# A change to a kernel

A Trainium2 kernel in raw Bass. Each change is traced through the code before it is run; then its result is given, and at the end why.

## The inputs

From the reference program:

~~~python
D_MODEL = 1024
BATCH = 1
SEQ = 1024
DEPTH = 2
N_MIXERS = 2
N_SWA_LAYERS = (DEPTH + 1) // 2
N_DIFF_LAYERS = DEPTH // 2
HEAD_DIM = 64
QBLK = 128
SWA_HEADS = D_MODEL // HEAD_DIM
SWA_KV_HEADS = SWA_HEADS // 4
SWA_GROUP = SWA_HEADS // SWA_KV_HEADS
WINDOW = 128
KBLK = QBLK + 2 * WINDOW
SWA_QKV_WIDTH = (SWA_HEADS + 2 * SWA_KV_HEADS) * HEAD_DIM
DIFF_HEADS = D_MODEL // (2 * HEAD_DIM)
DIFF_VDIM = 2 * HEAD_DIM
DIFF_QKV_WIDTH = 2 * DIFF_HEADS * HEAD_DIM * 2 + DIFF_HEADS * DIFF_VDIM
N_GROUPS = 4
EXPERTS_PER_GROUP = 8
N_EXPERTS = N_GROUPS * EXPERTS_PER_GROUP
TOP_K = 2
D_EXPERT = D_MODEL // 2
MOE_BLK = 128
NORM_EPS = 1e-6
SUBLN_EPS = 1e-5
kernel_name = "hybrid_swa_diffattn_hmoe_encoder"
_drawn_inputs = setup_inputs
def setup_inputs(seed: int = 0) -> dict:
    key = jax.random.key(seed)
    ks = jax.random.split(key, 20)
    f32 = jnp.float32
    nrm = lambda k, shape, scale: jax.random.normal(k, shape, f32) * scale
    return {
        "x": jax.random.normal(ks[0], (BATCH, SEQ, D_MODEL), f32),
        "norm_mix": 1.0 + nrm(ks[1], (DEPTH, D_MODEL), 0.02),
        "norm_ffn": 1.0 + nrm(ks[2], (DEPTH, D_MODEL), 0.02),
        "swa_w_qkv": nrm(ks[3], (N_SWA_LAYERS, D_MODEL, SWA_QKV_WIDTH), D_MODEL ** -0.5),
        "swa_w_o": nrm(ks[4], (N_SWA_LAYERS, SWA_HEADS * HEAD_DIM, D_MODEL), (SWA_HEADS * HEAD_DIM) ** -0.5),
        "swa_sink": nrm(ks[5], (N_SWA_LAYERS, SWA_HEADS), 0.5),
        "diff_w_qkv": nrm(ks[6], (N_DIFF_LAYERS, D_MODEL, DIFF_QKV_WIDTH), D_MODEL ** -0.5),
        "diff_w_o": nrm(ks[7], (N_DIFF_LAYERS, DIFF_HEADS * DIFF_VDIM, D_MODEL), (DIFF_HEADS * DIFF_VDIM) ** -0.5),
        "diff_lambda": nrm(ks[8], (N_DIFF_LAYERS, 4, HEAD_DIM), 0.1),
        "diff_subln": 1.0 + nrm(ks[9], (N_DIFF_LAYERS, DIFF_VDIM), 0.02),
        "moe_w_group": nrm(ks[10], (DEPTH, D_MODEL, N_GROUPS), D_MODEL ** -0.5),
        "moe_b_group": nrm(ks[11], (DEPTH, N_GROUPS), 0.01),
        "moe_w_router": nrm(ks[12], (DEPTH, D_MODEL, N_EXPERTS), D_MODEL ** -0.5),
        "moe_b_router": nrm(ks[13], (DEPTH, N_EXPERTS), 0.01),
        "moe_w_gate": nrm(ks[14], (DEPTH, N_EXPERTS, D_MODEL, D_EXPERT), D_MODEL ** -0.5),
        "moe_w_up": nrm(ks[15], (DEPTH, N_EXPERTS, D_MODEL, D_EXPERT), D_MODEL ** -0.5),
        "moe_w_down": nrm(ks[16], (DEPTH, N_EXPERTS, D_EXPERT, D_MODEL), D_EXPERT ** -0.5),
        "final_norm": 1.0 + nrm(ks[17], (D_MODEL,), 0.02),
    }
def setup_inputs(seed=0):
    import zlib
    import numpy as np
    out = dict(_drawn_inputs(seed))
    spreads = {}
    factors = {}
    for name, (base, spread) in spreads.items():
        noise = np.random.default_rng([zlib.crc32(name.encode()), seed]).standard_normal(out[name].shape)
        drawn = base * np.exp(spread * noise) if base else spread * noise
        out[name] = jnp.asarray(drawn.astype(out[name].dtype))
    for name, factor in factors.items():
        out[name] = (out[name] * factor).astype(out[name].dtype)
    return out
~~~

## The kernel

This version passes the check below. Parts that the changes do not touch are left out, as marked.

~~~python
import math
from contextlib import ExitStack
import concourse.bass as bass
from concourse import mybir
F32 = mybir.dt.float32
F32R = mybir.dt.float32r
I32 = mybir.dt.int32
ALU = mybir.AluOpType
ACT = mybir.ActivationFunctionType
AX = mybir.AxisListType.X
P = 128
T = 1024
D = 1024
NT = T // P
KD = D // P
HALF = 512
HEAD = 64
Q_SCALE = HEAD ** -0.5
NORM_EPS = 1e-6
SUBLN_EPS = 1e-5
MASKED = -1e30
HALVES = (slice(0, 64), slice(64, 128))
GROUPS = 4
PER_GROUP = 8
EXPERTS = GROUPS * PER_GROUP
HIDDEN = 512
KH = HIDDEN // P
TOP_K = 2
CAP = 96
SPARE = T * TOP_K // CAP
ROWS = EXPERTS + SPARE
COLS = ROWS + 2
STEPS = T // CAP
PIECE = KD * HIDDEN // 2
EARLY = 4
# ... lines 36 to 40 left out
        instruction.then_inc(self.sem, 1)
        self.eng.wait_ge(self.sem, self.base + self.n)
def wait_count(eng, sem, count):
    if not (isinstance(count, int) and count == 0):
        eng.wait_ge(sem, count)
def wait_apart(eng, sem, count, passed):
    eng.wait_ge(sem, count)
    eng.sem_inc(passed, 1)
class Trunk:
    def __init__(self, nc, stack):
        self.nc, self.stack, self.used = nc, stack, []
    def sem(self, name):
        handle = self.nc.alloc_semaphore(name=name)
        self.used.append(handle)
        return handle
    def lasting_sem(self, name):
        return self.nc.alloc_semaphore(name=name)
    def clear_semaphores(self):
        numbers = sorted(h.num for h in self.used)
        spans = []
        for n in numbers:
            if spans and spans[-1][1] == n:
                spans[-1][1] = n + 1
            else:
                spans.append([n, n + 1])
        with self.nc.Block() as block:
            @block.gpsimd
            def _(pool):
                for a, b in spans:
                    pool.sem_clear(range(a, b))
        for h in self.used:
            self.nc.release_semaphore(h)
        self.used = []
def setup(t):
    nc = t.nc
    keep = t.stack.enter_context
    t.x = keep(nc.sbuf_tensor("x_res", [P, NT, D], F32))
    t.ident = keep(nc.sbuf_tensor("ident", [P, P], F32))
    t.zero_col = keep(nc.sbuf_tensor("zero_col", [P, 1], F32))
    t.eps_col = keep(nc.sbuf_tensor("eps_col", [P, 1], F32))
    t.weight = keep(nc.sbuf_tensor("choice_weight", [P, 2, NT], F32))
    t.router = Router(t, keep)
    t.out_slot = keep(nc.sbuf_tensor("choice_slot", [P, 2 * NT], I32))
    t.shared = keep(nc.sbuf_tensor("shared", [P, 3 * 4 * 3 * P], F32))
    t.first_back = [t.shared[:, i * D:(i + 1) * D] for i in range(EARLY)]
    t.first_gathered = [t.lasting_sem(f"first_back_{i}") for i in range(EARLY)]
    t.first_count = [0] * EARLY
    made = t.sem("const_made")
    with nc.Block() as block:
        @block.gpsimd
        def _(pool):
            pool.memset(t.ident[:, :], 0.0).then_inc(made, 1)
            pool.memset(t.zero_col[:, :], 0.0)
            pool.memset(t.eps_col[:, :], NORM_EPS)
            pool.wait_ge(made, 1)
            pool.affine_select(out=t.ident[:, :], in_=t.ident[:, :], compare_op=ALU.not_equal, fill=1.0,
                               base=0, pattern=[[-1, P]], channel_multiplier=1).then_inc(made, 1)
class Router:
    def __init__(self, t, keep):
        sb = lambda what, *shape: keep(t.nc.sbuf_tensor(f"router_{what}", [P, *shape], F32))
        self.w, self.b, self.gain = sb("w", KD, GROUPS + EXPERTS), sb("b", GROUPS + EXPERTS), sb("gain", KD)
        self.loaded = t.lasting_sem("router_loaded")
    def load(self, sp, args, i):
        cut = GROUPS
        by_block = lambda a: a.rearrange("(k p) n -> p k n", p=P)
        sp.dma_start(self.w[:, :, 0:cut], by_block(args["moe_w_group"][i])).then_inc(self.loaded, 16)
        sp.dma_start(self.w[:, :, cut:], by_block(args["moe_w_router"][i])).then_inc(self.loaded, 16)
        sp.dma_start(self.b[:, 0:cut], args["moe_b_group"][i].unsqueeze(0).broadcast_to((P, GROUPS))).then_inc(self.loaded, 16)
        sp.dma_start(self.b[:, cut:], args["moe_b_router"][i].unsqueeze(0).broadcast_to((P, EXPERTS))).then_inc(self.loaded, 16)
        sp.dma_start(self.gain[:, :], args["norm_ffn"][i].rearrange("(k p) -> p k", p=P),
                     allow_slow_non_contiguous=True).then_inc(self.loaded, 16)
class Resident:
    def complete(self, eng, tt):
        pass
    def add(self, dve, tt):
        pass
# ... lines 117 to 263 left out
class Projections:
    COLS = 3 * P
# ... lines 266 to 278 left out
    def sync(self, sp, steps):
        self.norm.sync_free(sp)
        with sp.Fori(1, steps) as step:
            sp.wait_ge(self.lo_done, 3 * step)
            self.load(sp, step)
# ... lines 284 to 366 left out
def windowed_attention(t, gain, w_qkv, w_o, sink, x_rows, args):
    nc = t.nc
    KV = 4
    QH = 4
    NQ = KV * QH
    WIN = 3 * P
    blocks = [(max(i - 1, 0), min(i + 1, NT - 1)) for i in range(NT)]
    tiles = [b - a + 1 for a, b in blocks]
    before = [sum(tiles[:i]) for i in range(NT)]
    TILES = sum(tiles)
    with ExitStack() as ctx:
        sb = lambda *a: ctx.enter_context(nc.sbuf_tensor(*a))
        S = ctx.enter_context(nc.psum_tensor("a0_S", [P, 4, HALF], F32))
        TO = ctx.enter_context(nc.psum_tensor("a0_TO", [P, 4, HALF], F32))
        TB, O = TO[:, 0:2, :], TO[:, 2:4, :]
# ... lines 382 to 391 left out
        sinks = sb("a0_sinks", [P, NQ], F32)
        sink4 = sb("a0_sink4", [P, QH], F32)
        top4 = sb("a0_top4", [P, 2, QH], F32)
        neg4 = sb("a0_neg4", [P, 2, QH], F32)
        snk4 = sb("a0_snk4", [P, 2, QH], F32)
        sum4 = sb("a0_sum4", [P, 2, QH], F32)
        exs4 = sb("a0_exs4", [P, 2, QH], F32)
        inv4 = sb("a0_inv4", [P, 2, QH], F32)
        oT = t.x[:, :, :].rearrange("p a (k n) -> p a k n", k=KD)
        projections = Projections(t, "a0", w_qkv, lambda g: ((g * (QH * HEAD), QH * HEAD), (NQ * HEAD + g * HEAD, HEAD),
                                                             ((NQ + KV) * HEAD + g * HEAD, HEAD)),
                                  norm, probs[:, 0:2, :, :].rearrange("p a b c -> p (a b c)"), sb,
                                  ((0, 0), (1, 0), (2, 0), (0, 1), (1, 1), (2, 1)))
        out_proj = OutProjection(t, "a0o", w_o, x_rows, projections, KV, S)
        zero_rows = norm.gain_b[0:CAP, :]
        sink_loaded = t.sem("a0_sink_loaded")
        projected = lambda o: S[:, o, :] if o < 4 else O[:, o - 4, :]
        proj_done, hi_ready, parts_ready = projections.done, t.sem("a0_hi_ready"), t.sem("a0_parts_ready")
        v_turned, v_rows_ready = t.sem("a0_v_turned"), t.sem("a0_v_rows_ready")
        scores, scores_seen, biased = t.sem("a0_scores"), t.sem("a0_scores_seen"), t.sem("a0_biased")
        stats, exp_done, probs_ready = t.sem("a0_stats"), t.sem("a0_exp_done"), t.sem("a0_probs_ready")
        p_turned, pT_ready = t.sem("a0_p_turned"), t.sem("a0_pT_ready")
        pv_done, oT_ready = t.sem("a0_pv_done"), t.sem("a0_oT_ready")
        spare_zeroed = t.sem("spare_zeroed")
        dve_own, prep, zeroed, iota_done = t.sem("a0_dve_own"), t.sem("a0_prep"), t.sem("a0_zeroed"), t.sem("a0_iota")
        with nc.Block() as block:
            @block.sync
            def _(sp):
                norm.sync_load(sp)
                norm.source.load(sp)
                sp.dma_start(sinks[:, :], sink.broadcast_to((P, NQ))).then_inc(sink_loaded, 16)
                projections.load(sp, 0)
                projections.sync(sp, KV)
                sp.wait_ge(zeroed, 1)
                spare_rows = t.dram[1].rearrange("(r c) n -> r c n", c=CAP)[EXPERTS:ROWS]
                sp.dma_start(spare_rows.rearrange("r c n -> c r n"), zero_rows.unsqueeze(1)
                             .broadcast_to((CAP, SPARE, D))).then_inc(spare_zeroed, 16)
                out_proj.sync(sp)
                t.router.load(sp, args, 0)
                sp.wait_ge(spare_zeroed, 16)
            @block.gpsimd
            def _(pool):
                pool.iota(dist[:, :].bitcast(I32), pattern=[[-1, WIN]], base=P, channel_multiplier=1).then_inc(iota_done, 1)
                pool.wait_ge(norm.hn_ready, NT)
                pool.memset(zero_rows, 0.0).then_inc(zeroed, 1)
                for k in range(KD):
                    out_proj.low_weights(pool, k)
            @block.scalar
            def _(act):
                norm.scalar(act, [lambda j=j: projections.high_part(act, 0, j) for j in range(3)])
                def group(g, last_group):
# ... lines 443 to 467 left out
                    for i in range(NT):
# ... lines 469 to 479 left out
                        if i == 3 and not last_group:
                            projections.high_part(act, g + 1, 2)
                with act.Fori(0, KV - 1) as g:
                    group(g, False)
                group(KV - 1, True)
                for tt in range(NT):
                    act.wait_ge(oT_ready, (KV - 1) * NT + tt + 1)
# ... lines 487 to 492 left out
            def _(dve):
# ... lines 494 to 505 left out
                OWN = 4 + 5 * NT
# ... lines 507 to 514 left out
                def group(g, last_group):
                    own = Step(dve, dve_own, OWN * g)
                    own(dve.tensor_copy(sink4[:, :], sinks[:, bass.ds(g * QH, QH)]))
                    def value_rows(b):
                        dve.wait_ge(v_turned, 2 * g + b + 1)
                        source = TB[:, b, :].rearrange("p (a c) -> p a c", c=P)[:, :, HEAD:P]
                        for copy in range(2):
                            last = dve.tensor_copy(v_rows[:, 4 * b:4 * b + 4, copy, :], source)
                        last.then_inc(v_rows_ready, 1)
                    def masked_scores(i):
                        n = 8 * g + i
# ... lines 526 to 590 left out
                    assert own.n == OWN
                with dve.Fori(0, KV - 1) as g:
                    group(g, False)
                group(KV - 1, True)
                for tt in range(NT):
                    if 1 < tt + 1 < NT:
# ... lines 597 to 599 left out
            def _(pe):
                def group(g, first_group):
                    def value_rows(b):
                        pe.wait_ge(hi_ready, 6 * g + 3 + 3 * b)
                        for a in range(4):
                            last = pe.transpose(TB[:, b, a * P:(a + 1) * P], kvT[:, (4 * b + a) * P:(4 * b + a + 1) * P],
                                                t.ident[:, :])
                        last.then_inc(v_turned, 1)
                    def head_scores(i):
                        n = 8 * g + i
                        a, b = blocks[i]
                        if i == 0:
                            pe.wait_ge(parts_ready, 6 * g + 4)
                        if i == 3:
                            pe.wait_ge(parts_ready, 6 * g + 6)
                        for h in range(QH):
                            if i >= 1:
                                pe.wait_ge(biased, 4 * (n - 1) + h + 1)
                            for k_part in (k_hi, k_lo):
                                last = pe.matmul(S[:, h, 0:tiles[i] * P], q_parts[:, h, i * P:(i + 1) * P],
                                                 k_part[:, a * P:(b + 1) * P], start=(k_part is k_hi), stop=(k_part is k_lo))
                            last.then_inc(scores, 1)
# ... lines 622 to 647 left out
                    for o in range(6):
# ... lines 649 to 652 left out
                        if o == 4:
                            head_scores(0)
                            value_rows(0)
                    head_scores(1)
                    value_rows(1)
                    for i in range(NT):
                        if i + 2 < NT:
                            head_scores(i + 2)
                        if i == 0:
                            pe.wait_ge(v_rows_ready, 2 * g + 2)
                        product(i)
                group(0, True)
                with pe.Fori(1, KV) as g:
                    group(g, False)
                for tt in range(NT):
                    out_proj.tensor(pe, tt)
def route(t, name, gain, layer, moe):
    nc = t.nc
    NL = GROUPS + EXPERTS
    PAD = EXPERTS // 2
    PARTS = ((0, NT // 2), (NT // 2, NT))
    with ExitStack() as ctx:
        sb = lambda *a: ctx.enter_context(nc.sbuf_tensor(*a))
        ps = lambda *a: ctx.enter_context(nc.psum_tensor(*a))
# ... lines 677 to 709 left out
        seen = v("seen", NT, EXPERTS)
        code = v("code", 2, NT)
        hot = v("hot", 2, NT * EXPERTS)
        hots = sb(f"{name}_hots", [P, NT + 1, EXPERTS], F32R)
        diff, ex, den = v("diff", NT), v("ex", NT), v("den", NT)
        pick = v("pick", 2, NT * EXPERTS)
        place, extra0, more = v("place", 2 * NT), v("extra0", 2 * NT), v("more", 2 * NT)
        over = v("over", EXPERTS * STEPS)
        runs, first = v("runs", 2, PAD + EXPERTS), v("first", EXPERTS)
        stepped = v("stepped", 2 * NT * STEPS)
        expert, row, slot_of_row = (v(what, 2 * NT) for what in ("expert", "row", "slot_of_row"))
        owner_cmp, owner = v("owner_cmp", EXPERTS), v("owner", 1)
        steps_of = v("steps_of", STEPS)
        s = lambda what: t.sem(f"{name}_{what}")
        made, fixed = s("made"), s("fixed")
        gain_loaded, squared, rms_ready, inverted, rows_ready = (s(n) for n in
                                                                 ("gain_loaded", "squared", "rms", "inverted", "rows_ready"))
        x_turned, xT_ready, logits_done, lT_ready, lg_done = (s(n) for n in
                                                              ("x_turned", "xT_ready", "logits_done", "lT_ready", "lg_done"))
        w_scaled = s("w_scaled")
        rows_stored = [s(f"rows_stored_{i}") for i in range(BUFS)]
        own_s, act_in, act_out = s("own"), s("act_in"), s("act_out")
        owners_counted, owners_turned = s("owners_counted"), s("owners_turned")
        hot_ready, counted, slots_hot, tabled = s("hot_ready"), s("counted"), s("slots_hot"), s("tabled")
        table_ready = s("table_ready")
        with nc.Block() as block:
            @block.sync
            def _(sp):
                sp.dma_start(gain_b[:, :], gain.broadcast_to((P, D))).then_inc(gain_loaded, 16)
                for piece in range(2):
                    moe.load(sp, 0, piece, 0)
                for tt in range(NT):
                    sp.wait_ge(rows_ready, tt + 1)
                    sp.dma_start(moe.hn_rows[tt * P:(tt + 1) * P, :], hn[:, tt % BUFS, :]).then_inc(rows_stored[tt % BUFS], 16)
                for w in range(1, 3):
                    for piece in range(2):
                        moe.load(sp, w, piece, 0)
                for stored in rows_stored:
                    sp.wait_ge(stored, 16 * NT // BUFS)
            @block.gpsimd
            def _(pool):
                pool.memset(ones[:, :], 1.0).then_inc(made, 1)
                pool.iota(count_i[:, :], pattern=[[1, CAP]], base=0, channel_multiplier=0).then_inc(made, 1)
                pool.iota(at_i[:, :], pattern=[[0, 1]], base=0, channel_multiplier=1).then_inc(made, 1)
                pool.iota(tile_i[:, :, :], pattern=[[0, 2], [1, NT]], base=0, channel_multiplier=0).then_inc(made, 1)
                pool.wait_ge(made, 1)
                pool.affine_select(out=below[:, :], in_=ones[:, :], compare_op=ALU.is_gt, fill=0.0, base=0,
                                   pattern=[[1, P]], channel_multiplier=-1).then_inc(made, 1)
                for stored in rows_stored:
                    pool.wait_ge(stored, 16 * NT // BUFS)
                pool.wait_ge(table_ready, 1)
                moe.gather(pool, moe.table[:, 0:1])
            @block.scalar
            def _(act):
                def logits_out(part):
                    a, b = PARTS[part]
                    act.wait_ge(logits_done, b)
                    act.copy(lT[:, a * P:b * P], L_ps[0:NL, part, :]).then_inc(lT_ready, 1)
                for tt in range(NT):
                    if tt:
                        act.wait_ge(squared, tt)
                    act.activation(junk[:, :], t.x[:, tt, :], ACT.Square, bias=t.zero_col[:, :],
                                   accum_out=ssq[:, tt:tt + 1]).then_inc(squared, 1)
                    if tt == PARTS[1][0] + 1:
                        logits_out(0)
                    act.wait_ge(x_turned, tt + 1)
                    if tt >= 2:
                        act.wait_ge(logits_done, tt - 1)
                    act.copy(xT[:, tt % 2, :, :], turned(tt)).then_inc(xT_ready, 1)
                    act.wait_ge(squared, tt + 1)
                    act.activation(rms[:, tt:tt + 1], ssq[:, tt:tt + 1], ACT.Sqrt, bias=t.eps_col[:, :],
                                   scale=1.0 / D).then_inc(rms_ready, 1)
                logits_out(1)
                act.wait_ge(act_in, 2)
                act.activation(gd[:, :, :], gd[:, :, :], ACT.Exp, bias=t.zero_col[:, :]).then_inc(act_out, 1)
                act.wait_ge(act_in, 3)
                act.activation(ex[:, :], diff[:, :], ACT.Exp, bias=t.zero_col[:, :]).then_inc(act_out, 1)
                for w in range(2):
                    for piece in range(2):
                        act.wait_ge(moe.raw_loaded[w][piece], 16)
                        moe.high_part(act, w, piece)
            @block.tensor
            def _(pe):
# ... lines 793 to 842 left out
                pe.wait_ge(owners_counted, 1)
                pe.matmul(owner_ps, owner[:, :], t.ident[:, :], start=True, stop=True).then_inc(owners_turned, 1)
            @block.vector
            def _(dve):
# ... lines 847 to 977 left out
def differential_attention(t, gain, w_qkv, w_o, lam, subln, lambda_init, x_rows, args):
    nc = t.nc
    HEADS = 8
    VD = 2 * HEAD
    QK = HEADS * 2 * HEAD
    SPAN = 2 * T - P
    with ExitStack() as ctx:
        sb = lambda *a: ctx.enter_context(nc.sbuf_tensor(*a))
        S = ctx.enter_context(nc.psum_tensor("a1_S", [P, 4, HALF], F32))
        TO = ctx.enter_context(nc.psum_tensor("a1_TO", [P, 4, HALF], F32))
        TB, O = TO[:, 0:2, :], TO[:, 2:4, :]
# ... lines 989 to 998 left out
        vT = mixT[:, 1, :]
        lam_b = t.shared[:, 4 * T:4 * T + 4 * HEAD].rearrange("p (a b) -> p a b", b=HEAD)
        lam_2 = t.shared[:, 4 * T + 4 * HEAD:4 * T + 6 * HEAD].rearrange("p (a b) -> p a b", b=HEAD)
        rest = 4 * T + 6 * HEAD
        lam_s = sb("a1_lam_s", [P, 2], F32)
        lam_neg = sb("a1_lam_neg", [P, 1], F32)
        sub_g = sb("a1_sub_g", [P, 1], F32)
        top2, neg2, sum2 = (t.shared[:, rest + 4 * i:rest + 4 * i + 4].rearrange("p (a b) -> p a b", b=2) for i in range(3))
        inv2 = t.shared[:, rest + 12:rest + 20].rearrange("p (a b) -> p a b", b=2)
        ratio = sb("a1_ratio", [P, 2], F32)
        o_ss, o_rms, o_rstd = (lam_b[:, i, :].rearrange("p (a b) -> p a b", b=HEADS) for i in range(3))
        projections = Projections(t, "a1", w_qkv, lambda h: ((h * P, P), (QK + h * P, P), (2 * QK + h * P, P)), norm,
                                  mix[:, 0:3, :].rearrange("p a b -> p (a b)"), sb,
                                  ((0, 0), (1, 0), (0, 1), (1, 1), (2, 0), (2, 1)))
        out_proj = OutProjection(t, "a1o", w_o, x_rows, projections, HEADS, S)
        lam_loaded, x_stored = t.sem("a1_lam_loaded"), t.sem("a1_x_stored")
        projected = lambda o: S[:, o, :] if o < 4 else O[:, o - 4, :]
        proj_done, hi_ready, parts_ready = projections.done, t.sem("a1_hi_ready"), t.sem("a1_parts_ready")
        vT_ready, v_turned, v_rows_ready = (t.sem(f"a1_{n}") for n in ("vT_ready", "v_turned", "v_rows_ready"))
        scores, scores_seen, biased = t.sem("a1_scores"), t.sem("a1_scores_seen"), t.sem("a1_biased")
        stats, exp_done, mixed_ready = t.sem("a1_stats"), t.sem("a1_exp_done"), t.sem("a1_mixed_ready")
        m_turned, mixT_ready, pv_done, o_ready = t.sem("a1_m_turned"), t.sem("a1_mixT_ready"), t.sem("a1_pv_done"), t.sem("a1_o_ready")
        dve_own, prep, iota_done = t.sem("a1_dve_own"), t.sem("a1_prep"), t.sem("a1_iota")
        lam_in, lam_out = t.sem("a1_lam_in"), t.sem("a1_lam_out")
        o_squared, rms_out, scaled, o_turned = (t.sem(f"a1_{n}") for n in ("o_squared", "rms_out", "scaled", "o_turned"))
        with nc.Block() as block:
            @block.sync
            def _(sp):
                norm.sync_load(sp)
                sp.dma_start(lam_b[:, :, :], lam.unsqueeze(0).broadcast_to((P, 4, HEAD))).then_inc(lam_loaded, 16)
                sp.dma_start(sub_g[:, :], subln.unsqueeze(1), allow_slow_non_contiguous=True).then_inc(lam_loaded, 16)
                norm.source.complete(sp, 1)
                projections.load(sp, 0)
                norm.source.complete(sp, NT - 1)
                for tt in range(NT):
                    sp.dma_start(x_rows[tt * P:(tt + 1) * P, :], t.x[:, tt, :]).then_inc(x_stored, 16)
                projections.sync(sp, HEADS)
                out_proj.sync(sp)
                t.router.load(sp, args, 1)
            @block.gpsimd
            def _(pool):
                norm.source.gather(pool)
                pool.iota(bias[:, :].bitcast(I32), pattern=[[-1, SPAN]], base=T - P, channel_multiplier=1).then_inc(iota_done, 1)
                pool.memset(sub_eps[:, :], SUBLN_EPS).then_inc(iota_done, 1)
                for k in range(KD):
                    out_proj.low_weights(pool, k)
            @block.scalar
            def _(act):
                norm.scalar(act, [lambda j=j: projections.high_part(act, 0, j) for j in range(3)])
                act.wait_ge(lam_in, 1)
                act.activation(lam_s[:, :], lam_s[:, :], ACT.Exp, bias=t.zero_col[:, :]).then_inc(lam_out, 1)
                def head(h, last_head):
# ... lines 1051 to 1064 left out
                    for o in range(6):
# ... lines 1066 to 1077 left out
                        else:
                            act.copy(vT[:, cols], out).then_inc(vT_ready, 1)
                            act.wait_ge(v_turned, 2 * h + n + 1)
                            act.copy(v_rows[:, 4 * n:4 * n + 4, :], TB[:, n, :].rearrange("p (a b) -> p a b", b=VD))\
                               .then_inc(v_rows_ready, 1)
                        if n == 1 and j < 2 and not last_head:
                            projections.high_part(act, h + 1, j)
# ... lines 1085 to 1103 left out
                    act.wait_ge(o_squared, NT * h + NT)
                with act.Fori(0, HEADS - 1) as h:
                    head(h, False)
                head(HEADS - 1, True)
                act.activation(o_rms[:, :, :], o_ss[:, :, :], ACT.Sqrt, bias=sub_eps[:, :], scale=1.0 / VD).then_inc(rms_out, 1)
                for tt in range(NT):
# ... lines 1110 to 1116 left out
            def _(dve):
# ... lines 1118 to 1136 left out
                OWN = 2 * NT + 1
                def head(h, last_head):
# ... lines 1139 to 1201 left out
                    assert own.n == OWN
                with dve.Fori(0, HEADS - 1) as h:
                    head(h, False)
                head(HEADS - 1, True)
                own = Step(dve, prep, prepared)
                dve.wait_ge(rms_out, 1)
# ... lines 1208 to 1228 left out
            def _(pe):
                def head(h, first_head):
                    def value_rows(b):
                        pe.wait_ge(vT_ready, 2 * h + b + 1)
                        for a in range(4):
                            last = pe.transpose(TB[:, b, a * P:(a + 1) * P], vT[:, (4 * b + a) * P:(4 * b + a + 1) * P],
                                                t.ident[:, :])
                        last.then_inc(v_turned, 1)
                    def head_scores(i):
                        n = NT * h + i
                        for c in range(2):
                            if i >= 1:
                                pe.wait_ge(biased, 2 * (n - 1) + c + 1)
                            for b in range(2):
                                for k_part in (k_hi, k_lo):
                                    last = pe.matmul(S[:, 2 * c + b, :], q_parts[:, c, i * P:(i + 1) * P],
                                                     k_part[:, c, b * HALF:(b + 1) * HALF],
                                                     start=(k_part is k_hi), stop=(k_part is k_lo))
                            last.then_inc(scores, 1)
                    def product(i):
                        n = NT * h + i
                        pe.wait_ge(mixed_ready, n + 1)
                        for b in range(2):
                            if i >= 1:
                                pe.wait_ge(mixT_ready, 2 * (n - 1) + b + 1)
                            for a in range(4):
                                k = 4 * b + a
                                last = pe.transpose(TB[:, b, a * P:(a + 1) * P], mixed[:, i % 2, k * P:(k + 1) * P],
                                                    t.ident[:, :])
                            last.then_inc(m_turned, 1)
                        if i >= 2:
                            pe.wait_ge(o_ready, n - 1)
                        for k in range(KD):
                            if k % 4 == 0:
                                pe.wait_ge(mixT_ready, 2 * n + k // 4 + 1)
                            last = pe.matmul(O[:, i % 2, 0:VD], mixT[:, i % 2, k * P:(k + 1) * P], v_rows[:, k, :],
                                             start=(k == 0), stop=(k == KD - 1))
                        last.then_inc(pv_done, 1)
                    for o in range(6):
                        (j, n), out = projections.order[o], projected(o)
                        if o == 4:
                            pe.wait_ge(parts_ready, 4 * h + 1)
                        projections.tensor(pe, out, h, o, first_head)
                        if o == 4:
                            pe.wait_ge(parts_ready, 4 * h + 4)
                            head_scores(0)
                            value_rows(0)
                    head_scores(1)
                    value_rows(1)
                    for i in range(NT):
                        if i + 2 < NT:
                            head_scores(i + 2)
                        if i == 0:
                            pe.wait_ge(v_rows_ready, 2 * h + 2)
                        product(i)
                head(0, True)
                with pe.Fori(1, HEADS) as h:
                    head(h, False)
                def turn_o(tt):
                    pe.wait_ge(scaled, tt + 1)
                    for b in range(2):
                        if tt >= 1:
                            pe.wait_ge(out_proj.o_lo_done, 2 * (tt - 1) + b + 1)
                        for a in range(4):
                            last = pe.transpose(TB[:, b, a * P:(a + 1) * P], o_rows[:, tt, 4 * b + a, :], t.ident[:, :])
                        last.then_inc(o_turned, 1)
                turn_o(0)
                for tt in range(NT):
                    if tt + 1 < NT:
                        turn_o(tt + 1)
                    out_proj.tensor(pe, tt)
def final_norm(t, gain, out):
    nc = t.nc
    BUFS = 8
    with ExitStack() as ctx:
        sb = lambda *a: ctx.enter_context(nc.sbuf_tensor(*a))
        back = sb("f_back", [P, BUFS - EARLY, D], F32)
        source = Combined(t, "f", [back[:, i, :] for i in range(BUFS - EARLY)])
        gain_b, junk = sb("f_gain", [P, D], F32), sb("f_junk", [P, D], F32)
        rows = sb("f_rows", [P, NT, D], F32)
        ssq, rms, rstd = sb("f_ssq", [P, NT], F32), sb("f_rms", [P, NT], F32), sb("f_rstd", [P, NT], F32)
        gain_loaded, squared, rms_ready, chain, ready, stored = (
            t.sem(f"f_{n}") for n in ("gain_loaded", "squared", "rms_ready", "chain", "ready", "stored"))
        with nc.Block() as block:
            @block.sync
            def _(sp):
                sp.dma_start(gain_b[:, :], gain.broadcast_to((P, D))).then_inc(gain_loaded, 16)
                for tt in range(NT):
                    sp.wait_ge(ready, tt + 1)
                    sp.dma_start(out[0, tt * P:(tt + 1) * P, :], rows[:, tt, :]).then_inc(stored, 16)
                sp.wait_ge(stored, 16 * NT)
            @block.gpsimd
            def _(pool):
                source.gather(pool)
            @block.scalar
            def _(act):
                for tt in range(NT):
                    source.complete(act, tt)
                    if tt:
                        act.wait_ge(squared, tt)
                    act.activation(junk[:, :], t.x[:, tt, :], ACT.Square, bias=t.zero_col[:, :],
                                   accum_out=ssq[:, tt:tt + 1]).then_inc(squared, 1)
                    act.wait_ge(squared, tt + 1)
                    act.activation(rms[:, tt:tt + 1], ssq[:, tt:tt + 1], ACT.Sqrt, bias=t.eps_col[:, :],
                                   scale=1.0 / D).then_inc(rms_ready, 1)
            @block.vector
            def _(dve):
                source.add(dve, 0)
                for tt in range(NT):
                    if tt + 1 < NT:
                        source.add(dve, tt + 1)
                    dve.wait_ge(rms_ready, tt + 1)
                    dve.reciprocal(rstd[:, tt:tt + 1], rms[:, tt:tt + 1]).then_inc(chain, 1)
                    if tt == 0:
                        dve.wait_ge(gain_loaded, 16)
                    dve.wait_ge(chain, tt + 1)
                    dve.scalar_tensor_tensor(out=rows[:, tt, :], in0=t.x[:, tt, :], scalar=rstd[:, tt:tt + 1],
                                             in1=gain_b[:, :], op0=ALU.mult, op1=ALU.mult).then_inc(ready, 1)
class Experts:
    def __init__(self, t, name, w_gate, w_up, w_down, dram, ctx):
        nc = t.nc
        sb = lambda *a: ctx.enter_context(nc.sbuf_tensor(*a))
# ... lines 1351 to 1358 left out
        s = lambda what: t.sem(f"{name}_{what}")
        self.gathered = t.lasting_sem(f"{name}_gathered")
        names = ("gate", "up", "down")
        self.raw_loaded = [[s(f"{w}_loaded_{piece}") for piece in range(2)] for w in names]
# ... lines 1363 to 1378 left out
           .then_inc(self.lo_done[w], 1)
    def gather(self, pool, rows):
        pool.indirect_dma_start(out=self.xg[:, :], out_offset=None, in_=self.hn_rows,
                                in_offset=bass.IndirectOffsetOnAxis(rows, 0)).then_inc(self.gathered, 16)
    def run(self):
        t, nc, name = self.t, self.t.nc, self.name
        with ExitStack() as ctx:
            sb = lambda *a: ctx.enter_context(nc.sbuf_tensor(*a))
            ps = lambda *a: ctx.enter_context(nc.psum_tensor(*a))
            self.hi.append(sb(f"{name}_hi_down", [P, KH * D], F32R))
            self.lo.append(sb(f"{name}_lo_down", [P, KH * D], F32R))
            hi, lo, lo_done = self.hi, self.lo, self.lo_done
            pick, xg, gathered = sb(f"{name}_pick", [CAP, 1], I32), self.xg, self.gathered
            x_hi, x_lo = sb(f"{name}_x_hi", [P, KD * CAP], F32R), sb(f"{name}_x_lo", [P, KD * CAP], F32R)
            gated = sb(f"{name}_gated", [CAP, HIDDEN], F32)
            hid = sb(f"{name}_hid", [CAP, HIDDEN], F32)
            h_hi, h_lo = sb(f"{name}_h_hi", [P, KH * CAP], F32R), sb(f"{name}_h_lo", [P, KH * CAP], F32R)
            y = sb(f"{name}_y", [CAP, D], F32)
            G, U, HT = ps(f"{name}_G", [P, HALF], F32), ps(f"{name}_U", [P, HALF], F32), ps(f"{name}_HT", [P, HALF], F32)
            Y, XT = ps(f"{name}_Y", [P, 2, HALF], F32), ps(f"{name}_XT", [P, 2, HALF], F32)
            s = lambda what: t.sem(f"{name}_{what}")
            gate_done, up_done, down_done = s("gate_done"), s("up_done"), s("down_done")
            picked, x_turned, x_hi_done, x_lo_done = s("picked"), s("x_turned"), s("x_hi"), s("x_lo")
            gated_done, hid_done, h_turned, h_hi_done, h_lo_done = s("gated"), s("hid"), s("h_turned"), s("h_hi"), s("h_lo")
            pick_seen = s("pick_seen")
            y_copied, y_stored = s("y_copied"), s("y_stored")
            def steady_blocks(eng):
                return eng.value_load(self.control[0:1, 0:1], min_val=EXPERTS - 3, max_val=ROWS - 3)
            def in_turn(eng, step):
                last = steady_blocks(eng) + 2
                step(0, True, False)
                step(1, False, False)
                with eng.Fori(2, last) as b:
                    step(b, False, False)
                step(last, False, True)
                return last
            with nc.Block() as block:
                @block.sync
                def _(sp):
                    def load(w, piece, b, expert):
                        sp.wait_ge(lo_done[w], 2 * b + piece - 1)
                        self.load(sp, w, piece, expert)
                    def expert_of(b):
                        return sp.value_load(self.control[0:1, bass.ds(b + 1, 1)], min_val=0, max_val=EXPERTS - 1)
                    last = steady_blocks(sp) + 2
                    for w in range(3):
                        for piece in range(2):
                            load(w, piece, 1, 1)
                    second = expert_of(2)
                    for w in range(2):
                        for piece in range(2):
                            load(w, piece, 2, second)
                    with sp.Fori(2, last) as b:
                        following, expert = expert_of(b + 1), expert_of(b)
                        for w in range(2):
                            for piece in range(2):
                                load(w, piece, b + 1, following)
                        for piece in range(2):
                            load(2, piece, b, expert)
                    expert = expert_of(last)
                    for piece in range(2):
                        sp.wait_ge(lo_done[0], 2 * last + 1 + piece)
                        self.load(sp, 2, piece, expert, 0)
                @block.gpsimd
                def _(pool):
                    def gather(b):
                        pool.wait_ge(gathered, 16 * b)
                        pool.tensor_copy(pick[:, :], self.table[:, b:b + 1] if isinstance(b, int) else self.table[:, bass.ds(b, 1)])\
                            .then_inc(picked, 1)
                        pool.wait_ge(x_turned, b)
                        wait_apart(pool, picked, b, pick_seen)
                        self.gather(pool, pick[:, :])
                    def store(b):
                        pool.wait_ge(y_copied, b + 1)
                        rows = self.out_rows.rearrange("(r c) n -> r c n", c=CAP)
                        pool.dma_start(rows[b] if isinstance(b, int) else rows[bass.ds(b, 1)].rearrange("r c n -> (r c) n"),
                                       y[:, :]).then_inc(y_stored, 16)
                    last = steady_blocks(pool) + 2
                    for b in range(1, 4):
                        gather(b)
                    store(0)
                    with pool.Fori(2, last - 1) as b:
                        gather(b + 2)
                        store(b - 1)
                    for b in (last - 2, last - 1, last):
                        store(b)
                    wait_apart(pool, y_stored, 16 * (last + 1), pick_seen)
                    for m in range(EARLY):
                        gather_back(t, pool, m, t.first_back[m], t.first_gathered[m])
# ... lines 1468 to 1478 left out
                def _(pe):
                    def turn_x(b):
                        pe.wait_ge(gathered, 16 * (b + 1))
                        wait_count(pe, x_lo_done, 2 * b)
                        for half in range(2):
                            for k in range(4):
                                kk = 4 * half + k
                                last = pe.transpose(XT[:, half, k * CAP:(k + 1) * CAP], xg[:, kk * P:(kk + 1) * P],
                                                    t.ident[0:CAP, 0:CAP])
                        last.then_inc(x_turned, 1)
                    def turn_h(b):
                        pe.wait_ge(hid_done, b + 1)
                        wait_count(pe, h_lo_done, b)
                        for k in range(KH):
                            last = pe.transpose(HT[:, k * CAP:(k + 1) * CAP], hid[:, k * P:(k + 1) * P],
                                                t.ident[0:CAP, 0:CAP])
                        last.then_inc(h_turned, 1)
                    def down(b, last=False):
                        w = 0 if last else 2
                        pe.wait_ge(h_lo_done, b + 1)
                        wait_count(pe, y_copied, b)
                        for piece in range(2):
                            pe.wait_ge(lo_done[w], 2 * b + piece + (3 if last else 1))
                            times(pe, (Y[0:CAP, 0, :], Y[0:CAP, 1, :]), (h_hi, h_lo), (hi[w], lo[w]), KH, D, piece)\
                                .then_inc(down_done, 1)
                    def step(b, first, last):
                        pe.wait_ge(x_lo_done, 2 * b + 2)
                        if not first:
                            pe.wait_ge(gated_done, b)
                        for piece in range(2):
                            pe.wait_ge(lo_done[0], 2 * b + piece + 1)
                            times(pe, (G[0:CAP, :],), (x_hi, x_lo), (hi[0], lo[0]), KD, HIDDEN, piece).then_inc(gate_done, 1)
                        if not first:
                            turn_h(b - 1)
                            pe.wait_ge(hid_done, b)
                        for piece in range(2):
                            pe.wait_ge(lo_done[1], 2 * b + piece + 1)
                            times(pe, (U[0:CAP, :],), (x_hi, x_lo), (hi[1], lo[1]), KD, HIDDEN, piece).then_inc(up_done, 1)
                        if not last:
                            turn_x(b + 1)
                        if not first:
                            down(b - 1)
                    turn_x(0)
                    last = in_turn(pe, step)
                    turn_h(last)
                    down(last, True)
                @block.scalar
                def _(act):
                    def split(w, b, piece, first=False):
                        act.wait_ge(self.raw_loaded[w][piece], 16 * (b + 1))
                        if not first:
                            act.wait_ge((gate_done, up_done, down_done)[w], 2 * b + piece - 1)
                        self.high_part(act, w, piece)
                    def x_part(b):
                        act.wait_ge(x_turned, b + 1)
                        for half in range(2):
                            act.copy(x_hi[:, half * 4 * CAP:(half + 1) * 4 * CAP], XT[:, half, 0:4 * CAP]).then_inc(x_hi_done, 1)
                    def h_part(b):
                        act.wait_ge(h_turned, b + 1)
                        act.copy(h_hi[:, :], HT[:, 0:KH * CAP]).then_inc(h_hi_done, 1)
                    def y_part(b):
                        act.wait_ge(down_done, 2 * b + 2)
                        wait_count(act, y_stored, 16 * b)
                        act.copy(y[:, :].rearrange("q (n m) -> q n m", n=2), Y[0:CAP, :, :]).then_inc(y_copied, 1)
                    def step(b, first, last):
                        act.wait_ge(gate_done, 2 * b + 2)
                        wait_count(act, hid_done, b)
                        act.activation(gated[:, :], G[0:CAP, :], ACT.Silu, bias=t.zero_col[0:CAP, :]).then_inc(gated_done, 1)
                        if not first:
                            h_part(b - 1)
                        split(0, b + 1, 0)
                        split(0, b + 1, 1)
                        if not last:
                            split(1, b + 1, 0)
                            x_part(b + 1)
                            split(1, b + 1, 1)
                        if not (first or last):
                            split(2, b, 0)
                        if not first:
                            y_part(b - 1)
                        if not (first or last):
                            split(2, b, 1)
                    x_part(0)
                    split(2, 0, 0, True)
                    split(2, 0, 1, True)
                    last = in_turn(act, step)
                    h_part(last)
                    y_part(last)
                @block.vector
                def _(dve):
                    def x_part(b):
                        for half in range(2):
                            dve.wait_ge(x_hi_done, 2 * b + half + 1)
                            cut = slice(half * 4 * CAP, (half + 1) * 4 * CAP)
                            dve.tensor_tensor(x_lo[:, cut], XT[:, half, 0:4 * CAP], x_hi[:, cut].bitcast(F32), ALU.subtract)\
                               .then_inc(x_lo_done, 1)
                    def h_part(b):
                        dve.wait_ge(h_hi_done, b + 1)
                        dve.tensor_tensor(h_lo[:, :], HT[:, 0:KH * CAP], h_hi[:, :].bitcast(F32), ALU.subtract)\
                           .then_inc(h_lo_done, 1)
                    def gate_times_up(b):
                        dve.wait_ge(gated_done, b + 1)
                        dve.wait_ge(up_done, 2 * b + 2)
                        dve.tensor_tensor(hid[:, :].rearrange("q (k p) -> q p k", k=KH), gated[:, :]
                                          .rearrange("q (p k) -> q p k", k=KH), U[0:CAP, :]
                                          .rearrange("q (p k) -> q p k", k=KH), ALU.mult).then_inc(hid_done, 1)
                    def step(b, first, last):
                        if not first:
                            h_part(b - 1)
                        self.low_part(dve, 0, b + 1, 0)
                        self.low_part(dve, 0, b + 1, 1)
                        if not last:
                            self.low_part(dve, 1, b + 1, 0)
                            x_part(b + 1)
                            self.low_part(dve, 1, b + 1, 1)
                        gate_times_up(b)
                        if not (first or last):
                            self.low_part(dve, 2, b, 0)
                            self.low_part(dve, 2, b, 1)
                    self.low_part(dve, 0, 0, 1)
                    x_part(0)
                    self.low_part(dve, 1, 0, 0)
                    self.low_part(dve, 1, 0, 1)
                    self.low_part(dve, 2, 0, 0)
                    self.low_part(dve, 2, 0, 1)
                    last = in_turn(dve, step)
                    h_part(last)
def mixture(t, name, args, layer):
    with ExitStack() as ctx:
        moe = Experts(t, name, args["moe_w_gate"][layer], args["moe_w_up"][layer], args["moe_w_down"][layer],
                      t.dram, ctx)
        route(t, f"{name}r", args["norm_ffn"][layer:layer + 1, :], layer, moe)
        moe.run()
def program(nc, args, out, stages=99):
    with ExitStack() as stack:
        t = Trunk(nc, stack)
        dram = lambda n, shape, dt: nc.dram_tensor(n, shape, dt, kind="Internal").ap()
        t.dram = (dram("hn_rows", (T, D), F32), dram("out_rows", (ROWS * CAP, D), F32))
        setup(t)
        if stages >= 1:
            windowed_attention(t, args["norm_mix"][0:1, :], args["swa_w_qkv"][0], args["swa_w_o"][0],
                               args["swa_sink"][0:1, :], args["x"][0], args)
        if stages >= 2:
            mixture(t, "m0", args, 0)
            t.clear_semaphores()
        if stages >= 3:
            differential_attention(t, args["norm_mix"][1:2, :], args["diff_w_qkv"][0], args["diff_w_o"][0],
                                   args["diff_lambda"][0], args["diff_subln"][0], 0.8 - 0.6 * math.exp(-0.3), dram("x_rows", (T, D), F32), args)
        if stages >= 4:
            mixture(t, "m1", args, 1)
        if stages >= 5:
            return final_norm(t, args["final_norm"].unsqueeze(0), out)
        stored = t.sem("out_stored")
        with nc.Block() as block:
            @block.sync
            def _(sp):
                for tt in range(NT):
                    sp.dma_start(out[0, tt * P:(tt + 1) * P, :], t.x[:, tt, :]).then_inc(stored, 16)
                sp.wait_ge(stored, 16 * NT)
_INS = ("x", "norm_mix", "norm_ffn", "swa_w_qkv", "swa_w_o", "swa_sink", "diff_w_qkv", "diff_w_o", "diff_lambda",
        "diff_subln", "moe_w_group", "moe_b_group", "moe_w_router", "moe_b_router", "moe_w_gate", "moe_w_up",
        "moe_w_down", "final_norm")
def kernel(**inputs):
    import numpy as np
    import concourse.bacc as bacc
    from concourse.bass_utils import run_bass_kernel_spmd
    nc = bacc.Bacc("TRN2", target_bir_lowering=False, num_devices=1)
    arrays, args = {}, {}
    for name in _INS:
        a = np.ascontiguousarray(inputs[name])
        arrays[f"in_{name}_dram"] = a
        args[name] = nc.dram_tensor(f"in_{name}_dram", a.shape, mybir.dt.from_np(a.dtype), kind="ExternalInput").ap()
    out = nc.dram_tensor("out_0_dram", (1, T, D), F32, kind="ExternalOutput").ap()
    program(nc, args, out)
    r = run_bass_kernel_spmd(nc, [arrays], core_ids=[0])
    return r.results[0]["out_0_dram"]
~~~

## The check

Each version is built for the chip and then run in the instruction-level simulator with its race detector on. The run must end, and the outputs must be finite and agree with the reference within bounds. A version can fail by a data race, a semaphore race, a deadlock, NaN or inf, wrong values, a read of memory that it has not written, or a refusal by the build. The simulator fills memory that was never written with NaN and refuses most reads of bytes that still belong to an earlier tile.

## Change 1, to the kernel above

~~~diff
--- before.py
+++ after.py
@@ -63,7 +63,7 @@
                 spans[-1][1] = n + 1
             else:
                 spans.append([n, n + 1])
-        with self.nc.Block() as block:
+        with self.nc.Block(no_gpsimd_drain=True) as block:
             @block.gpsimd
             def _(pool):
                 for a, b in spans:
@@ -86,7 +86,7 @@
     t.first_gathered = [t.lasting_sem(f"first_back_{i}") for i in range(EARLY)]
     t.first_count = [0] * EARLY
     made = t.sem("const_made")
-    with nc.Block() as block:
+    with nc.Block(no_gpsimd_drain=True) as block:
         @block.gpsimd
         def _(pool):
             pool.memset(t.ident[:, :], 0.0).then_inc(made, 1)
@@ -414,7 +414,7 @@
         pv_done, oT_ready = t.sem("a0_pv_done"), t.sem("a0_oT_ready")
         spare_zeroed = t.sem("spare_zeroed")
         dve_own, prep, zeroed, iota_done = t.sem("a0_dve_own"), t.sem("a0_prep"), t.sem("a0_zeroed"), t.sem("a0_iota")
-        with nc.Block() as block:
+        with nc.Block(no_gpsimd_drain=True) as block:
             @block.sync
             def _(sp):
                 norm.sync_load(sp)
@@ -732,7 +732,7 @@
         owners_counted, owners_turned = s("owners_counted"), s("owners_turned")
         hot_ready, counted, slots_hot, tabled = s("hot_ready"), s("counted"), s("slots_hot"), s("tabled")
         table_ready = s("table_ready")
-        with nc.Block() as block:
+        with nc.Block(no_gpsimd_drain=True) as block:
             @block.sync
             def _(sp):
                 sp.dma_start(gain_b[:, :], gain.broadcast_to((P, D))).then_inc(gain_loaded, 16)
@@ -1021,7 +1021,7 @@
         dve_own, prep, iota_done = t.sem("a1_dve_own"), t.sem("a1_prep"), t.sem("a1_iota")
         lam_in, lam_out = t.sem("a1_lam_in"), t.sem("a1_lam_out")
         o_squared, rms_out, scaled, o_turned = (t.sem(f"a1_{n}") for n in ("o_squared", "rms_out", "scaled", "o_turned"))
-        with nc.Block() as block:
+        with nc.Block(no_gpsimd_drain=True) as block:
             @block.sync
             def _(sp):
                 norm.sync_load(sp)
@@ -1256,6 +1256,8 @@
                                 last = pe.transpose(TB[:, b, a * P:(a + 1) * P], mixed[:, i % 2, k * P:(k + 1) * P],
                                                     t.ident[:, :])
                             last.then_inc(m_turned, 1)
+                        if i + 3 < NT:
+                            head_scores(i + 3)
                         if i >= 2:
                             pe.wait_ge(o_ready, n - 1)
                         for k in range(KD):
@@ -1275,11 +1277,9 @@
                             value_rows(0)
                     head_scores(1)
                     value_rows(1)
+                    head_scores(2)
+                    pe.wait_ge(v_rows_ready, 2 * h + 2)
                     for i in range(NT):
-                        if i + 2 < NT:
-                            head_scores(i + 2)
-                        if i == 0:
-                            pe.wait_ge(v_rows_ready, 2 * h + 2)
                         product(i)
                 head(0, True)
                 with pe.Fori(1, HEADS) as h:
@@ -1309,7 +1309,7 @@
         ssq, rms, rstd = sb("f_ssq", [P, NT], F32), sb("f_rms", [P, NT], F32), sb("f_rstd", [P, NT], F32)
         gain_loaded, squared, rms_ready, chain, ready, stored = (
             t.sem(f"f_{n}") for n in ("gain_loaded", "squared", "rms_ready", "chain", "ready", "stored"))
-        with nc.Block() as block:
+        with nc.Block(no_gpsimd_drain=True) as block:
             @block.sync
             def _(sp):
                 sp.dma_start(gain_b[:, :], gain.broadcast_to((P, D))).then_inc(gain_loaded, 16)
@@ -1412,7 +1412,7 @@
                     step(b, False, False)
                 step(last, False, True)
                 return last
-            with nc.Block() as block:
+            with nc.Block(no_gpsimd_drain=True) as block:
                 @block.sync
                 def _(sp):
                     def load(w, piece, b, expert):
@@ -1629,7 +1629,7 @@
         if stages >= 5:
             return final_norm(t, args["final_norm"].unsqueeze(0), out)
         stored = t.sem("out_stored")
-        with nc.Block() as block:
+        with nc.Block(no_gpsimd_drain=True) as block:
             @block.sync
             def _(sp):
                 for tt in range(NT):
~~~

### Trace

1. Hunks, in order.
- `clear_semaphores`, `setup`, `windowed_attention`, `route`, `differential_attention`, `final_norm`, `Experts.run` and the tail of `program` each open `nc.Block(no_gpsimd_drain=True)`. This alters how Pool leaves a block. It touches whatever Pool leaves in flight.
- In `product(i)` of the differential attention, `if i + 3 < NT: head_scores(i + 3)` is inserted after the transposes and before the `o_ready` wait. It touches S banks 0 to 3, `biased` and `scores`.
- In the head loop, `head_scores(2)` and the `v_rows_ready` wait come out of the `i` loop, and `head_scores(i + 2)` leaves it.

2. Which scores are issued, and how often? Before the change: `head_scores(0)` inside the projections, then 1, then 2 to 7 from the loop at i = 0..5. After: 0, 1, 2 directly, then 3 to 7 from `product(0)` to `product(4)`. At i = 5, `5 + 3 < 8` is false. Each index is issued once and in the same order. `scores` still gains 2 per index, 16 per head, so the unseen waits on its counts see the same meanings.

3. PE order at the first trips of head 0. Before: scores 2, wait v_rows 2, transposes 0, PV 0, scores 3, transposes 1, PV 1. After: scores 2, wait v_rows 2, transposes 0, scores 3, PV 0, transposes 1, scores 4, PV 1. So only the pair (scores i+3, PV i) is swapped. The middle trip i = 3: transposes 3, scores 6, wait `o_ready` n - 1, PV 3. The last trips i = 5, 6, 7 have no insert.

4. Is S overwritten before it is read? For index i+3, m = 8h + i + 3, and `pe.wait_ge(biased, 2 * (n - 1) + c + 1)` inside `head_scores` uses its own `n = NT * h + i`. For index 3 of head 0 the waits are 5 and 6, that is, both halves of index 2 consumed. The guard travels with the function, so S banks 2c and 2c+1 stay protected as before.

5. PSUM groups: each score group writes a whole bank with `start` on `k_hi` and `stop` on `k_lo`, in S. PV writes `O[:, i % 2, 0:VD]`, another bank, and its own group is not yet open when the scores run. The transposes write TB banks 0 and 1. No group is split by the insert; the first-matmul clearing of a bank touches no partial sum of PV.

6. Could another engine have relied on `scores` i+3 to mean that PV i had finished? The Trainium skill, on TensorE, states that matmuls complete in program order, so the old order did imply this, and the new one implies only that transposes i finished. PV i reads `mixT[:, i % 2]` and `v_rows`. The next writer of that `mixT` slot fills it from transposes i + 2, which PE issues after PV i and PV i + 1. A writer that reads that TB data therefore starts after PV i. The next write into `mixed[:, i % 2]` needs transposes i, which still precede scores i+3.

7. `v_rows` of the next head: ACT writes after `act.wait_ge(v_turned, 2 * h + n + 1)`, and those transposes follow PV 7 of the previous head. O at i + 2: `o_ready` n - 1 is still waited on before the matmul, and `projected(4)`, `projected(5)` come after all eight products. Their order relative to PV is unchanged.

8. Could the swap deadlock? PV i now waits for `biased` of index i + 2. At i = 0, PE needs `biased` 6 before it issues PV 0. DVE or ACT needs scores 2, already issued, for that. The cycle exists if the engine producing `biased` 5 and 6 first waits for `pv_done` 1. PE has already issued transposes 0, so a wait on `m_turned` 2 is met. At i = 4 the same holds for `biased` of index 6 against `pv_done` 5.

9. The bodies that decide it (in lines 1085 to 1103 and 1139 to 1201) are left out. The printed PE side shows that `biased` i + 1 already had to come before PV i; the new demand reaches one index further. Whether an output step of index i stands before the bias of i + 2 cannot be read. This remains a real but unproved risk.

10. The moved `pe.wait_ge(v_rows_ready, 2 * h + 2)`: ACT makes those rows after `v_turned`, and `value_rows(0)` and `value_rows(1)` are issued earlier. Before, it also stood after `head_scores(2)`. Same place in PE order, closed.

11. Now the block option. Does anything rest on Pool's drain? In `setup`, `pool.memset(t.zero_col[:, :], 0.0)` and the `eps_col` memset carry no increment, and `made` after `affine_select` has no consumer outside Pool. ACT reads `t.zero_col` in the next block. Only the block's end orders them. If the option removed all completion of Pool there, this would be an unordered read. What the end-of-block barrier does for Pool once that option is given is not printed, and the Trainium skill does not say what the builder's option omits. It says only that a drain waits for an idle engine while a plain sequencer increment does not.

12. Other Pool work: `zero_rows` memset has `zeroed`, waited on by SP, which also waits for `spare_zeroed` 16. The iotas of the two attentions and `sub_eps` carry `iota_done`. `y` stores are waited on through `wait_apart(pool, y_stored, 16 * (last + 1), pick_seen)`. `rows_stored` is waited on by SP. These do not lean on the drain.

13. DMAs left in flight: `moe.gather` at the end of `route` increments `self.gathered`, a lasting semaphore, and PE waits `gathered` 16 before `turn_x(0)`; `xg` belongs to the outer `ctx`. Pool waits `gathered` 16 before reusing `xg`.

14. The `gather_back` calls at the end of `run` write `t.first_back[m]`, floats 0 to 4095 of `shared`, with lasting semaphores. The next stage's `lam_b` starts at 4 * T = 4096 and `inv2` ends at 4500 of 4608: disjoint. `clear_semaphores` clears only `self.used`, so these increments do not meet a clear. The source's `add` on DVE is the consumer. The design already treats these DMAs as outliving a block.

15. `clear_semaphores` itself: clears are sequencer work on Pool, followed by the block's end, so dropping an engine drain leaves them in Pool's program order. Most of the earlier increments have consumers in earlier blocks.

16. Weighing: the score swap keeps counts, banks and guards, and was placed after the transposes, which saves the `mixed` slot. The riskiest new access is `head_scores(i + 3)` over S, closed by its `biased` wait. Two doubts remain: the end-of-block handling of `zero_col` and `eps_col` (a data race if Pool is not ordered), and a hidden DVE order that would deadlock. Neither is shown by printed lines. The forecast is a pass, with the race first among failures.

Verdict before the run: it passes the check (chance of passing: 71 in 100).

### Result

The version failed with a data race.

~~~text
RaceCondition: Single-core race (core 0)
READ(zero_col) without proper synchronization with prior op WRITE(zero_col) which is Pool instruction #6, but this READ is only synchronized with Pool instructions through #5.
Prior Instruction I-53 :  PL Memset out=[dt.float32@zero_col_set:[[1, 128], [1, 1]]] mode=Const constant=0 
Current Instruction I-177 : ACT Activation wait:S[x_loaded_0]>=16 out=[dt.float32@a0n_rows_set:[[3072, 128], [1, 1024]], dt.float32@a0n_ssq_set:[[8, 128], [1, 1]]] in=[dt.float32@x_res_set:[[8192, 128], [1, 1024]], dt.float32@zero_col_set:[[1, 128], [1, 1]], 1, 0] func=ActivationFunctionType.Square  update:S[a0n_squared]++1
~~~

## Trying a fix

Step 11 found it: `zero_col` is the prior write, Pool #6, and ACT's first `Square` is the read, ordered only through #5. Unwaited `eps_col` and `affine_select` into `ident` share the slip. Pool can wait on all four increments before leaving `setup`; that keeps the option.

~~~diff
--- before.py
+++ after.py
@@ -91,9 +91,10 @@
         def _(pool):
             pool.memset(t.ident[:, :], 0.0).then_inc(made, 1)
-            pool.memset(t.zero_col[:, :], 0.0)
-            pool.memset(t.eps_col[:, :], NORM_EPS)
-            pool.wait_ge(made, 1)
+            pool.memset(t.zero_col[:, :], 0.0).then_inc(made, 1)
+            pool.memset(t.eps_col[:, :], NORM_EPS).then_inc(made, 1)
+            pool.wait_ge(made, 3)
             pool.affine_select(out=t.ident[:, :], in_=t.ident[:, :], compare_op=ALU.not_equal, fill=1.0,
                                base=0, pattern=[[-1, P]], channel_multiplier=1).then_inc(made, 1)
+            pool.wait_ge(made, 4)
 class Router:
     def __init__(self, t, keep):
~~~

Three memsets bring `made` to 3 and `affine_select` to 4; Pool waits for both counts, so every constant has landed before the block's end and later engines inherit that order. No memory or semaphore is added, and `made` has no other printed user. The left-out DVE order may still deadlock against `head_scores(i + 3)`, and a left-out Pool completion may show; both are less likely than a pass. Chance of passing: 74 in 100.

The patched version passed the check.

The run confirms that waiting on `made` in `setup` closes the race, that no further race shows under the option in the other blocks, and that the score swap ends; it was not run on a chip. The patch cures the fault and gives up no hunk. It does make `affine_select` wait for the `zero_col` and `eps_col` memsets, which it does not read, because `pool.wait_ge(made, 3)` now stands before it. No wait was tested alone, so those for `eps_col` and `ident` are not proven needed.

## Why change 1 failed

The deciding rule is that a write needs a completion signal that orders it before its reader. It comes from the message and the code; the Trainium skill's PSUM page adds that a sequencer waits only for dispatch, while a drain waits for an idle engine. Before the change, Pool's drain at the end of the `setup` block protected these lines.

On a chip the hazard is unordered in principle. Whether stale bytes would ever be read is unclear, because a DMA wait precedes the activation and the memset is tiny (not run).

The trace in hindsight. Step 11 reached the pair and then left the matter open because the option's effect "is not printed". The option's own name, `no_gpsimd_drain`, states it, and the step itself quoted the rule that a plain sequencer increment does not wait for an idle engine. The two together give the race.

Step 16 then ranked that finding as a doubt under a forecast of a pass, although the missing order depends on no schedule. Step 11 also stopped short of `t.ident`, though it saw that `made` after `affine_select` had no consumer outside Pool.

Step 15 closed the clears on Pool's program order with no quoted rule. The patched version keeps them under the option, and the check reports nothing there.

The deadlock doubt of steps 8 and 9 is not a second fault: the patched version keeps the score swap and ends in the simulator.

To carry over. When a change removes Pool's drain at a block's end, list each compute instruction and DMA of Pool in the block, with or without an increment, and find a wait or a drain that orders its completion before every later access, Pool's own included, that conflicts with it: a read or write of what it wrote, or a write of what it read. Where there is none, count it as a race, not as a doubt, unless both are DMAs of Pool and the later one only writes what the earlier one read.
